# A change to a kernel

A Trainium2 kernel in Tile. Each change is traced through the code before it is run; then its result is given, and at the end why.

## The inputs

From the reference program:

~~~python
D_MODEL = 1024
BATCH = 1
SEQ = 256
DEPTH = 2
GRID_W = 64
CTX_LEN = 256
HEAD_DIM = 64
ATTN_HEADS = 8
ATTN_WIDTH = ATTN_HEADS * HEAD_DIM
LRU_WIDTH = D_MODEL // 2
LRU_BLOCKS = 8
LRU_BLOCK = LRU_WIDTH // LRU_BLOCKS
LRU_C = 8.0
CONV_W = 4
NA_KH = 8
NA_KW = 16
MIX_WIDTH = ATTN_WIDTH + LRU_WIDTH
IN_COLS = 3 * ATTN_WIDTH + 2 * LRU_WIDTH
SPLITS = (ATTN_WIDTH, 2 * ATTN_WIDTH, 3 * ATTN_WIDTH, 3 * ATTN_WIDTH + LRU_WIDTH)
D_FF = 3584
N_EXPERTS = 8
TOP_K = 2
N_DENSE = (DEPTH + 1) // 2
N_MOE = DEPTH // 2
EPS = 1e-6
NEG_INF = -1e30
kernel_name = 'hybrid_natten_rglru_moe_dit'
_drawn_inputs = setup_inputs
def setup_inputs(seed: int = 0) -> dict:
    key = jax.random.key(seed)
    ks = jax.random.split(key, 28)
    f32 = jnp.float32
    D = D_MODEL
    def nrm(k, shape, s):
        return jax.random.normal(k, shape, f32) * s
    u = jax.random.uniform(ks[17], (DEPTH, 2, LRU_WIDTH), f32, 0.9, 0.999)
    a0 = u ** (1.0 / LRU_C)
    lam = jnp.log(a0) - jnp.log1p(-a0)
    return {
        'x': nrm(ks[0], (BATCH, SEQ, D), 1.0),
        'c': nrm(ks[1], (BATCH, D), 1.0),
        'ctx': nrm(ks[2], (BATCH, CTX_LEN, D), 1.0),
        'c_ctx': nrm(ks[3], (D,), 1.0),
        'ada_w': nrm(ks[4], (DEPTH, D, 6 * D), 0.3 * D ** -0.5),
        'ada_b': nrm(ks[5], (DEPTH, 6 * D), 0.02),
        'mix_norm_g': 1.0 + nrm(ks[6], (DEPTH, D), 0.05),
        'ffn_norm_g': 1.0 + nrm(ks[7], (DEPTH, D), 0.05),
        'w_in': nrm(ks[8], (DEPTH, D, IN_COLS), D ** -0.5),
        'w_out': nrm(ks[9], (DEPTH, MIX_WIDTH, D), MIX_WIDTH ** -0.5),
        'na_rpb': nrm(ks[10], (DEPTH, ATTN_HEADS, 2 * NA_KH - 1, 2 * NA_KW - 1), 0.02),
        'conv_w': nrm(ks[11], (DEPTH, CONV_W, LRU_WIDTH), CONV_W ** -0.5),
        'conv_b': nrm(ks[12], (DEPTH, LRU_WIDTH), 0.02),
        'lru_wa': nrm(ks[13], (DEPTH, 2, LRU_BLOCKS, LRU_BLOCK, LRU_BLOCK), LRU_BLOCK ** -0.5),
        'lru_ba': nrm(ks[14], (DEPTH, 2, LRU_WIDTH), 0.02),
        'lru_wx': nrm(ks[15], (DEPTH, 2, LRU_BLOCKS, LRU_BLOCK, LRU_BLOCK), LRU_BLOCK ** -0.5),
        'lru_bx': nrm(ks[16], (DEPTH, 2, LRU_WIDTH), 0.02),
        'lru_lam': lam,
        'ffn_w1': nrm(ks[18], (N_DENSE, D, D_FF), D ** -0.5),
        'ffn_w3': nrm(ks[19], (N_DENSE, D, D_FF), D ** -0.5),
        'ffn_w2': nrm(ks[20], (N_DENSE, D_FF, D), D_FF ** -0.5),
        'moe_router': nrm(ks[21], (N_MOE, D, N_EXPERTS), D ** -0.5),
        'moe_router_b': nrm(ks[22], (N_MOE, N_EXPERTS), 0.01),
        'moe_w1': nrm(ks[23], (N_MOE, N_EXPERTS, D, D_FF), D ** -0.5),
        'moe_w3': nrm(ks[24], (N_MOE, N_EXPERTS, D, D_FF), D ** -0.5),
        'moe_w2': nrm(ks[25], (N_MOE, N_EXPERTS, D_FF, D), D_FF ** -0.5),
        'final_g': 1.0 + nrm(ks[26], (D,), 0.05),
    }
def setup_inputs(seed=0):
    import zlib
    import numpy as np
    out = dict(_drawn_inputs(seed))
    spreads = {}
    factors = {'mix_norm_g': 3.781,
     'ffn_norm_g': 3.251,
     'na_rpb': 44.048,
     'lru_ba': 8.0,
     'lru_bx': 8.0,
     'moe_router_b': 17.211}
    for name, (base, spread) in spreads.items():
        noise = np.random.default_rng([zlib.crc32(name.encode()), seed]).standard_normal(out[name].shape)
        drawn = base * np.exp(spread * noise) if base else spread * noise
        out[name] = __import__('jax').numpy.asarray(drawn.astype(out[name].dtype))
    for name, factor in factors.items():
        out[name] = (out[name] * factor).astype(out[name].dtype)
    return out
~~~

## The kernel

This version passes the check below. Parts that the changes do not touch are left out, as marked.

~~~python
from contextlib import ExitStack
import numpy as np
import concourse.bass as bass
import concourse.tile as tile
from concourse import mybir
F32 = mybir.dt.float32
F32R = mybir.dt.float32r
I32 = mybir.dt.int32
U32 = mybir.dt.uint32
AF = mybir.ActivationFunctionType
ALU = mybir.AluOpType
AX = mybir.AxisListType
PSUM = bass.MemoryType.PSUM
P = 128
D = 1024
ND = D // P
NCTX = 256
NLAT = 256
T = NCTX + NLAT
DEPTH = 2
HEADS = 8
HD = 64
GW = 64
KH, KW = 8, 16
ROWS = NLAT // GW
LRU = 512
NLT = LRU // P
FF = 3584
NF = FF // P
NG = 4
GF = NF // NG
NE = 8
SLOTS = 128
EPS = 1e-6
NEG = -1e30
# ... lines 36 to 44 left out
K_UT = K_ID + P
K_IO = K_UT + P
K_MASK = K_IO + P
K_SEL = K_MASK + GW
K_N = K_SEL + 4
def constants():
# ... lines 51 to 56 left out
    cs = np.clip(cc - KW // 2, 0, GW - KW)
    ok = (cc[None, :] >= cs[:, None]) & (cc[None, :] < cs[:, None] + KW)
    k[:, K_MASK:K_MASK + GW] = np.tile(np.where(ok, 0.0, NEG), (2, 1))
# ... lines 60 to 64 left out
def layout(i):
# ... lines 66 to 71 left out
    cols = [np.stack([pt(f["c_ctx"]), pt(f["c"][0])], -1).reshape(P, -1)]
# ... lines 73 to 83 left out
    o["adaw"] = con(f["ada_w"].reshape(DEPTH, 4, 2, P, 6, D).transpose(0, 4, 1, 3, 2, 5)).reshape(DEPTH, 6, 4, P, 2048)
    o["w_in"] = con(f["w_in"].reshape(DEPTH, ND, P, 10, 2, P).transpose(0, 3, 2, 4, 1, 5)).reshape(DEPTH, 10, P, 2048)
    wv = f["w_in"][:, :, 1024:1536].reshape(DEPTH, ND, P, 2, 256).transpose(0, 3, 2, 1, 4)
    o["w_in"][:, 4:6] = wv.reshape(DEPTH, 2, P, 2048)
    o["w_out"] = con(f["w_out"].reshape(DEPTH, ND, P, 4, 2, P).transpose(0, 3, 2, 4, 1, 5)).reshape(DEPTH, 4, P, 2048)
    lw = np.zeros((DEPTH, P, 2, 2, NLT, P), np.float32)
    for g, n in enumerate(("lru_wa", "lru_wx")):
        w = f[n].reshape(DEPTH, 2, NLT, 2, HD, HD).transpose(0, 3, 4, 1, 2, 5)
        for s in range(2):
            lw[:, s * HD:(s + 1) * HD, :, g, :, s * HD:(s + 1) * HD] = w[:, s]
    o["lruw"] = lw.reshape(DEPTH, P, 2048)
    r2, c, s, k = np.meshgrid(np.arange(2), np.arange(GW), np.arange(6), np.arange(GW), indexing="ij")
    dr = s - 2 - r2 + KH - 1
    dc = np.clip(k - c, -(KW - 1), KW - 1) + KW - 1
    b = f["na_rpb"][:, :, dr.reshape(P, 6, GW), dc.reshape(P, 6, GW)]
    o["bias"] = con(b.transpose(0, 2, 1, 3, 4)).reshape(DEPTH, P, HEADS * 6 * GW)
    up = np.stack([f["ffn_w1"][0], f["ffn_w3"][0]])
    o["ffn_up"] = con(up.reshape(2, ND, P, NF, P).transpose(3, 2, 0, 1, 4)).reshape(NF, P, 2048)
    o["ffn_dn"] = con(f["ffn_w2"][0].reshape(NG, GF, P, 4, 2, P).transpose(0, 3, 2, 4, 1, 5)).reshape(NG, 4, P, GF * 256)
    up = np.stack([f["moe_w1"][0], f["moe_w3"][0]], 1)
    o["moe_up"] = con(up.reshape(NE, 2, 2, 4, P, 7, 512).transpose(0, 5, 1, 2, 4, 3, 6)).reshape(NE, 28, P, 2048)
    o["moe_dn"] = con(f["moe_w2"][0].reshape(NE, 14, 2, P, D).transpose(0, 1, 3, 2, 4)).reshape(NE, 14, P, 2048)
    o["rows"] = con(np.stack([f["ada_b"][1, 5 * D:], f["final_g"]]))
# ... lines 107 to 113 stand in the diff
class Trunk:
    def __init__(self, ctx, tc, a, out, dump=None):
# ... lines 116 to 129 stand in the diff
        return t
    def split_chunk(self, src, n=2048):
        nc = self.nc
        raw = self.load(src, n)
        m = n // 2
        out = []
        for i in range(2):
            hi = self.wpool.tile([P, 1024], F32R, tag="hi", name=self.nm("hi"), bufs=NHI)
            lo = self.wpool.tile([P, 1024], F32R, tag="lo", name=self.nm("lo"), bufs=NHI)
            r = raw[:, i * m:(i + 1) * m]
            nc.scalar.activation(hi[:, :m], r, AF.Copy)
            nc.vector.tensor_sub(lo[:, :m], r, hi[:, :m])
            out.append((hi, lo))
        return out
# ... lines 144 to 150 stand in the diff
        mm(out, lhsT=l[0], rhs=r[1], start=False, stop=False)
        mm(out, lhsT=l[1], rhs=r[0], start=False, stop=stop)
    def split_act(self, src, n=512):
        hi, lo = self.t2k(F32R, "ah"), self.t2k(F32R, "al")
        self.nc.scalar.activation(hi[:, :n], src, AF.Copy)
        self.nc.vector.tensor_sub(lo[:, :n], src, hi[:, :n])
        return hi, lo
    def setup(self):
        nc, tc, a, ctx = self.nc, self.tc, self.a, self.ctx
        cp = self.cp
        self.small = cp.tile([P, S_N], F32, name="small")
        nc.sync.dma_start(self.small, a["small"])
        self.k = cp.tile([P, K_N], F32, name="k")
        self.ident = self.k[:, K_ID:K_ID + P]
# ... lines 165 to 171 stand in the diff
        self.ones = cp.tile([P, P], F32, name="ones")
        nc.vector.memset(self.ones, 1.0)
        self.epst = cp.tile([P, 1], F32, name="epst")
        nc.vector.memset(self.epst, EPS)
        self.sT = cp.tile([P, ND, 32], F32, name="sT")
        nc.gpsimd.memset(self.sT, 0.0)
        nc.scalar.activation(self.sT[:, :, 0:2], self.small[:, S_C:S_C + 2 * ND].rearrange("p (d s) -> p d s", s=2), AF.Silu)
        self.ada = [cp.tile([P, 6, ND, 2], F32, name=f"ada{l}") for l in range(DEPTH)]
        self.gs = [cp.tile([P, 2, ND, 2], F32, name=f"gs{l}") for l in range(DEPTH)]
        self.adab = self.small[:, S_ADAB:S_MG].rearrange("p (l j d) -> p l j d", l=DEPTH, j=6)
        self.g2row = cp.tile([P, D], F32, name="g2row")
        self.lru_par()
    def lru_par(self):
        nc, cp = self.nc, self.cp
# ... lines 186 to 189 left out
        t = [cp.tile(shp, F32, name=f"lam{i}") for i in range(5)]
        v.scalar_tensor_tensor(t[0], lam, -1.0, lam, ALU.mult, ALU.max)
        nc.scalar.activation(t[1], t[0], AF.Exp, scale=-1.0)
        v.tensor_scalar(t[2], t[1], 2.0, None, ALU.add)
# ... lines 194 to 197 left out
        for c in (9, 7, 5, 3, 1):
            v.tensor_mul(t[3], t[3], t[2])
            v.tensor_scalar(t[3], t[3], 1.0 / c, None, ALU.add)
        v.tensor_mul(t[3], t[3], t[1])
        v.tensor_scalar(t[4], lam, -1.0, 0.0, ALU.mult, ALU.max)
        v.scalar_tensor_tensor(t[4], t[3], 2.0, t[4], ALU.mult, ALU.add)
        self.sp4 = cp.tile(shp, F32, name="sp4")
        self.sp4n = cp.tile(shp, F32, name="sp4n")
        v.tensor_scalar(self.sp4, t[4], 4.0, None, ALU.mult)
        v.tensor_scalar(self.sp4n, t[4], -4.0, None, ALU.mult)
        self.hb = cp.tile([P, DEPTH, NLT, 4], F32, name="hb")
        v.tensor_scalar(self.hb, lp[:, :, :, 5:9], 0.5, None, ALU.mult)
    def ada_steps(self, l, js):
        nc = self.nc
        for j in js:
            acc = None
            for kc in range(4):
                raw = self.load(self.a["adaw"][l, j, kc])
                if acc is None:
                    acc = self.bank("T")
                for kk in range(2):
                    for n in range(2):
                        q = kk * 2 + n
                        nc.tensor.matmul(acc[32 * q:32 * q + 32, :], lhsT=self.sT[:, kc * 2 + kk, :],
# ... lines 222 to 228 stand in the diff
                    for i in range(4):
                        nc.tensor.matmul(ptv[:, :, i, :], lhsT=rows[:, i * P:(i + 1) * P],
                                         rhs=self.sel, start=True, stop=True)
                    nc.vector.tensor_tensor(self.ada[l][:, j], pt[:, :16].rearrange("p (d s) -> p d s", s=2),
                                            self.adab[:, l, j, :, None].to_broadcast([P, ND, 2]), ALU.add)
                    if j in (1, 4):
                        o = S_MG if j == 1 else S_FG
                        g = self.small[:, o + l * ND:o + (l + 1) * ND][:, :, None].to_broadcast([P, ND, 2])
                        nc.vector.scalar_tensor_tensor(self.gs[l][:, j // 4], self.ada[l][:, j], 1.0, g, ALU.add, ALU.mult)
                    if l == 1 and j == 5:
                        self.g2_rows(rows)
                yield
    def g2_rows(self, rows):
        nc = self.nc
        nc.sync.dma_start(self.g2row, self.a["rows"][0].partition_broadcast(P))
        for n in range(2):
            pb = self.bank("T")
            nc.tensor.matmul(pb, lhsT=self.sel[:, n * 2 + 1:n * 2 + 2].to_broadcast([P, P]), rhs=rows, start=True, stop=True)
            g = self.g2row[:, n * 512:(n + 1) * 512]
            nc.vector.tensor_tensor(g, pb, g, ALU.add)
    def norm_stat(self, t0):
        nc = self.nc
        n = T - t0
        ss = self.bank("T")
        for d in range(ND):
            sq = self.t2k(nm="sq")
            nc.scalar.activation(sq[:, :n], self.hT[d][:, t0:], AF.Square)
            nc.tensor.matmul(ss[:, :n], lhsT=self.ones, rhs=sq[:, :n], start=d == 0, stop=d == ND - 1)
        y0, y2, v = self.t2k(nm="y0"), self.t2k(nm="y2"), self.t2k(nm="v")
        nc.scalar.activation(y0[:, :n], ss[:, :n], AF.Abs_reciprocal_sqrt, scale=1.0 / D, bias=self.epst[:, 0:1])
        nc.vector.tensor_scalar(v[:, :n], ss[:, :n], -0.5 / D, -0.5 * EPS, ALU.mult, ALU.add)
        nc.scalar.activation(y2[:, :n], y0[:, :n], AF.Square)
# ... lines 261 to 283 stand in the diff
            h = self.hT[d][:, s * NCTX:(s + 1) * NCTX]
            self.nc.vector.scalar_tensor_tensor(h, src[:, s * NCTX - t0:(s + 1) * NCTX - t0], self.ada[l][:, g, d, s:s + 1], h,
                                                ALU.mult, ALU.add)
    def first(self, srcs, at, n, t0, evac):
        halves = [h for s in srcs for h in (self.split_chunk(s) if isinstance(s, bass.AP) else s)]
        ps = [self.bank("acc" if i < 3 else "S") for i in range(len(halves))]
        for k in range(ND):
            w = slice(k * P, (k + 1) * P)
            for p, (hi, lo) in zip(ps, halves):
                self.mm3(p[:, :n], (hi[:, w], lo[:, w]), (at[k][0][:, t0:t0 + n], at[k][1][:, t0:t0 + n]), k == 0, k == ND - 1)
        for i, p in enumerate(ps):
            evac(i, p[:, :n])
    def proj(self, l, mc, at, t0, evac):
        n = T - t0
        for m, (hi, lo) in enumerate(self.split_chunk(self.a["w_in"][l, mc])):
            ps = self.bank()
            for k in range(ND):
                w = slice(k * P, (k + 1) * P)
                self.mm3(ps[:, :n], (hi[:, w], lo[:, w]), (at[k][0][:, t0:], at[k][1][:, t0:]), k == 0, k == ND - 1)
# ... lines 303 to 305 left out
    def proj_v(self, l, mc, at, vt):
        ch = self.split_chunk(self.a["w_in"][l, mc])
        for tt in range(4):
            ps = self.bank()
            for k in range(ND):
                hi, lo = ch[k // 4]
                w = slice(k % 4 * 256, (k % 4 + 1) * 256)
                t = slice(tt * P, (tt + 1) * P)
                self.mm3(ps[:, :256], (at[k][0][:, t], at[k][1][:, t]), (hi[:, w], lo[:, w]), k == 0, k == ND - 1)
                if k % 4 == 3:
                    yield
            self.nc.scalar.activation(vt[tt][:, (mc % 2) * 256:(mc % 2) * 256 + 256], ps[:, :256], AF.Copy)
    def conv(self, l, t, ps):
# ... lines 319 to 321 left out
        u = self.t2k(nm="u")
        uv = u.rearrange("p (s c) -> p s c", s=2)
        nc.scalar.activation(u, ps, AF.Identity, scale=par(1), bias=par(4))
        for j, (o, i) in ((0, (slice(1, None), slice(0, NCTX - 1))), (2, (slice(0, NCTX - 1), slice(1, None))),
                          (3, (slice(0, NCTX - 2), slice(2, None)))):
            nc.vector.scalar_tensor_tensor(uv[:, :, o], pv[:, :, i], par(j), uv[:, :, o], ALU.mult, ALU.add)
        return u
    def gates(self, l, t, u, lw):
        nc = self.nc
        st = []
        for d in range(2):
# ... lines 333 to 339 stand in the diff
            a_, q = self.t2k(nm="a"), self.t2k(nm="q")
# ... lines 341 to 349 stand in the diff
        return st
    def scan(self, st, ys):
        nc = self.nc
        for t, d, a_, m, iu in st:
            nc.scalar.activation(m, m, AF.Sqrt, scale=0.25)
        for t, d, a_, m, iu in st:
            nc.vector.tensor_mul(iu, iu, m)
            if d == 0:
                y = self.t2k(nm="yf")
                nc.vector.tensor_tensor_scan(y, a_, iu, 0.0, ALU.mult, ALU.add)
                ys[t] = y
            else:
                yb = self.t2k(nm="yb")
                nc.vector.tensor_tensor_scan(yb[:, NCTX - 1::-1], a_[:, NCTX - 1::-1], iu[:, NCTX - 1::-1], 0.0, ALU.mult, ALU.add)
                nc.vector.tensor_tensor_scan(yb[:, :NCTX - 1:-1], a_[:, :NCTX - 1:-1], iu[:, :NCTX - 1:-1], yb[:, 0:1], ALU.mult, ALU.add)
                nc.vector.tensor_add(ys[t], ys[t], yb)
    def attn(self, l, hts, t0, q, k, v, bias, mix, fill):
        nc = self.nc
        n = T - t0
        units = [(ht, qt, hh) for ht in hts for qt in range(t0 // P, 4) for hh in range(2)]
        sm, po = {}, {}
        def scores(u):
# ... lines 372 to 376 left out
            S = self.bank("S")
            nc.tensor.matmul(S[:, :w], lhsT=q[ht][r, qt * P - t0:(qt + 1) * P - t0], rhs=k[ht][r, :w], start=True, stop=True)
            mx = self.stat.tile([P, 4], F32, tag="mx", name=self.nm("mx"))
# ... lines 380 to 385 left out
            nc.scalar.activation(p[:, :w], S[:, :w], AF.Exp, bias=mx[:, 1:2] if lat else mx[:, 0:1], scale=-1.0,
                                 accum_out=mx[:, 2:3])
# ... lines 388 to 390 left out
        def turn(u):
            w = 4 * P if u[1] >= 2 else 2 * P
            p = sm[u]
            tp = self.bank("T")
# ... lines 395 to 399 left out
        def weigh(ua, ub):
            ht, qt, _ = ua
# ... lines 402 to 404 left out
            for kt in range(nk):
                for hh, u in enumerate((ua, ub)):
                    h = ht * 2 + hh
                    nc.tensor.matmul(po[ht][hh * HD:(hh + 1) * HD, qt * P - t0:(qt + 1) * P - t0],
                                     lhsT=v[kt][:, h * HD:(h + 1) * HD], rhs=sm[u][:, kt * P:(kt + 1) * P],
                                     start=kt == 0, stop=kt == nk - 1, tile_position=(0, hh * HD))
            if qt == 3:
                mix[ht] = self.split_act(po[ht][:, :n], n)
        m = len(units)
        for i in range(m + LAG + 4):
            if i < m:
                scores(units[i])
            j = i - LAG
            if 0 <= j < m:
                turn(units[j])
            j -= 2
# ... lines 421 to 440 stand in the diff
        def ev_q(t, ps):
            qT[t] = self.t2k(nm="q")
            nc.scalar.activation(qT[t][:, :n], ps, AF.Copy, scale=-(HD ** -0.5))
        def run(g):
            for _ in g:
                pass
        run(self.proj(l, 2, at, 0, ev_k))
        filler(4)
        st = self.gates(l, 0, us[0], lw) + self.gates(l, 1, us[1], lw)
        run(self.proj(l, 0, at, t0, ev_q))
# ... lines 451 to 463 stand in the diff
            bias.append(b)
        mix = [None] * ND
        def ev_g(t, ps):
            g = self.t2k(nm="g")
            nc.scalar.activation(g[:, :n], ps, AF.Gelu_apprx_tanh)
            nc.vector.tensor_mul(g[:, :n], g[:, :n], ys[t][:, t0:])
            mix[4 + t] = self.split_act(g[:, :n], n)
        def chain(*gs):
            for g in gs:
                yield from g
        for i, fl in enumerate((chain(self.proj(l, 3, at, 0, ev_k), self.proj(l, 1, at, t0, ev_q), self.proj_v(l, 5, at, vt)),
                                chain(self.proj(l, 8, at, t0, ev_g), self.proj(l, 9, at, t0, ev_g)))):
            nf = (FILL[l][i])
            self.attn(l, (2 * i, 2 * i + 1), t0, qT, kT, vt, bias, mix, lambda: [next(fl, None) for _ in range(nf)])
            run(fl)
        for c in range(4):
            for m, (hi, lo) in enumerate(self.split_chunk(self.a["w_out"][l, c])):
                ps = self.bank()
                for k in range(ND):
                    w = slice(k * P, (k + 1) * P)
                    self.mm3(ps[:, :n], (hi[:, w], lo[:, w]), (mix[k][0][:, :n], mix[k][1][:, :n]), k == 0, k == ND - 1)
                self.resid(l, 2, c * 2 + m, ps, t0)
# ... lines 486 to 492 stand in the diff
                s = self.t2k(nm="s")
                nc.scalar.activation(s, h1, AF.Silu)
                nc.vector.tensor_mul(s, s, h3)
                gt.append(self.split_act(s))
            for f in range(GF):
                src = self.a["ffn_up"][g * GF + f]
                if g == 0 and f == 0:
                    h = []
                    self.first([src, self.a["ffn_up"][1]], a2, T, 0, lambda i, ps: h.append(ps))
                    glu(h[0], h[1])
                    glu(h[2], h[3])
                elif g > 0 or f > 1:
                    h = []
                    for i, (hi, lo) in enumerate(self.split_chunk(src)):
                        ps = self.bank(("acc", "S")[i])
                        for k in range(ND):
                            w = slice(k * P, (k + 1) * P)
                            self.mm3(ps, (hi[:, w], lo[:, w]), a2[k], k == 0, k == ND - 1)
                        h.append(ps)
                    glu(*h)
                filler(1)
            for c in range(4):
                for m, (hi, lo) in enumerate(self.split_chunk(self.a["ffn_dn"][g, c], GF * 256)):
                    ps = self.bank()
                    for f in range(GF):
                        w = slice(f * P, (f + 1) * P)
                        self.mm3(ps, (hi[:, w], lo[:, w]), gt[f], f == 0, f == GF - 1)
                    self.resid(0, 5, c * 2 + m, ps, 0)
# ... lines 521 to 532 stand in the diff
        io8 = self.k[:, K_IO:K_IO + NE]
        for t in range(2):
            ts = slice(t * P, (t + 1) * P)
            pl = self.bank("S")
            for d in range(ND):
                nc.tensor.matmul(pl[:, :NE], lhsT=a2[d][:, ts], rhs=rt[:, d], start=d == 0, stop=d == ND - 1)
            lg = mp.tile([P, NE], F32, tag="lg", name=self.nm("lg"))
            v.tensor_add(lg, pl[:, :NE], rb)
            mx = mp.tile([P, 8], F32, tag="mx8", name=self.nm("mx8"))
            ix = mp.tile([P, 8], U32, tag="ix8", name=self.nm("ix8"))
            v.max(mx, lg)
            v.max_index(ix, mx, lg)
            fi = mp.tile([P, 8], F32, tag="fi8", name=self.nm("fi8"))
            v.tensor_copy(fi, ix)
            w = mp.tile([P, 4], F32, tag="wt", name=self.nm("wt"))
            v.tensor_sub(w[:, 0:1], mx[:, 1:2], mx[:, 0:1])
            nc.scalar.activation(w[:, 1:2], w[:, 0:1], AF.Exp)
            v.tensor_scalar(w[:, 2:3], w[:, 1:2], 1.0, None, ALU.add)
            v.reciprocal(w[:, 2:3], w[:, 2:3])
            v.tensor_mul(w[:, 3:4], w[:, 1:2], w[:, 2:3])
            m2 = mp.tile([P, NE], F32, tag="m2", name=self.nm("m2"))
            g2 = mp.tile([P, NE], F32, tag="g2", name=self.nm("g2"))
            v.tensor_scalar(m2, io8, fi[:, 1:2], None, ALU.is_equal)
            v.scalar_tensor_tensor(self.msk[:, t], io8, fi[:, 0:1], m2, ALU.is_equal, ALU.add)
            v.tensor_scalar(g2, m2, w[:, 3:4], None, ALU.mult)
            v.tensor_sub(m2, self.msk[:, t], m2)
            v.scalar_tensor_tensor(self.gate[:, t], m2, w[:, 2:3], g2, ALU.mult, ALU.add)
        pr = self.bank("S")
        ut = self.k[:, K_UT:K_UT + P]
        nc.tensor.matmul(pr[:, :NE], lhsT=ut, rhs=self.msk[:, 0], start=True, stop=True)
        nc.tensor.matmul(pr[:, NE:2 * NE], lhsT=self.ones, rhs=self.msk[:, 0], start=True, stop=False)
        nc.tensor.matmul(pr[:, NE:2 * NE], lhsT=ut, rhs=self.msk[:, 1], start=False, stop=True)
        nc.tensor.matmul(pr[:, 2 * NE:3 * NE], lhsT=self.ones, rhs=self.msk[:, 0], start=True, stop=False)
        nc.tensor.matmul(pr[:, 2 * NE:3 * NE], lhsT=self.ones, rhs=self.msk[:, 1], start=False, stop=True)
# ... lines 567 to 624 stand in the diff
                ps = self.bank(("acc", "S")[j])
                for kc in range(2):
                    ch = self.split_chunk(src(fc * 4 + j * 2 + kc))
                    for kk in range(4):
# ... lines 629 to 672 stand in the diff
        ga = lambda e: self.gather(col(self.msk, e), col(self.gate, e), col(self.rank, e))
        nxt = ga(0)
        for e in range(NE):
            xe, ogt = nxt
            g = self.expert_up(lambda c: self.a["moe_up"][e, c], xe)
            if e + 1 < NE:
# ... lines 679 to 727 stand in the diff
            self.ffn(filler)
            filler(24)
            self.dump("h2", self.hT)
# ... lines 731 to 737 stand in the diff
def kernel(**inputs):
    import concourse.bacc as bacc
    from concourse.bass_utils import run_bass_kernel_spmd
    nc = bacc.Bacc("TRN2", target_bir_lowering=False, num_devices=1)
    lay = layout(inputs)
    arrays, a = {}, {}
    for name in _INS:
        arrays[f"in_{name}_dram"] = lay[name]
        a[name] = nc.dram_tensor(f"in_{name}_dram", lay[name].shape, mybir.dt.from_np(lay[name].dtype), kind="ExternalInput").ap()
    out = nc.dram_tensor("out_0_dram", (NLAT, D), F32, kind="ExternalOutput").ap()
    with tile.TileContext(nc) as tc, ExitStack() as ctx:
        Trunk(ctx, tc, a, out).build()
    r = run_bass_kernel_spmd(nc, [arrays], core_ids=[0])
    return r.results[0]["out_0_dram"].reshape(1, NLAT, D)
~~~

## The check

Each version is built for the chip and then run in the instruction-level simulator with its race detector on. The run must end, and the outputs must be finite and agree with the reference within bounds. A version can fail by a data race, a semaphore race, a deadlock, NaN or inf, wrong values, a read of memory that it has not written, or a refusal by the build. The simulator fills memory that was never written with NaN and refuses most reads of bytes that still belong to an earlier tile. Tile gives a tile its slot at its first write; tiles of one tag take their slots in the order in which the code first writes them, while other ready work may be reordered; a deadlock over slots is found when the kernel is built. The race detector takes semaphore waits and drains, with what follows from them, as order. Queue order serves between TensorE's matmuls and transposes, except in the row-tile case below; on another engine it does not order a compute instruction's write after an earlier compute instruction's read, whatever the distance. It also counts as data races, when nothing orders them, two engines on one PSUM bank and 32-partition quadrant, reads included; two matmuls from different row tiles of one tiling mode into one bank and quadrant; and two Pool instructions in which different Q7 cores both read or both write the same 16 partitions, the cores being counted from each operand's start partition. A wait on an engine's compute instruction covers its earlier compute instructions. Most reads of SBUF or PSUM bytes last written under another tensor's name are refused, padding included.

## Change 1, to the kernel above

~~~diff
--- before.py
+++ after.py
@@ -107,7 +107,7 @@
     o["rb"] = con(f["moe_router_b"])
     o["consts"] = constants()
     return o
-RAW, RAW2, BIG, NHI = 3, 4, 44, 4
+RAW, RAW2, BASE, NHI = 6, 3, 44, 4
 LAG = 2
 FILL = ((1, 1), (2, 2))
 BANKS = {"acc": 3, "S": 3, "T": 2}
@@ -116,14 +116,14 @@
         self.tc, self.nc, self.a, self.out, self.ctx = tc, tc.nc, a, out, ctx
         self.dump = dump or (lambda *_: None)
         self.n = self.nload = 0
-        self.mp = None
+        self.late = None
     def nm(self, s):
         self.n += 1
         return f"{s}{self.n}"
     def load(self, src, n=2048):
         self.nload += 1
-        if self.mp is not None and self.nload % (RAW + RAW2) >= RAW:
-            t = self.mp.tile([P, 2048], F32, tag="raw2", name=self.nm("raw"), bufs=RAW2)
+        if self.late is not None and self.nload % (RAW + RAW2) >= RAW:
+            t = self.late.tile([P, 2048], F32, tag="raw2", name=self.nm("raw"), bufs=RAW2)
         else:
             t = self.wpool.tile([P, 2048], F32, tag="raw", name=self.nm("raw"), bufs=RAW)
         self.nc.sync.dma_start(t[:, :n], src)
@@ -144,7 +144,7 @@
     def bank(self, tag="acc"):
         return self.psum.tile([P, 512], F32, tag=tag, name=self.nm("ps"), bufs=BANKS[tag])
     def t2k(self, dt=F32, nm="t"):
-        return self.big.tile([P, 512], dt, tag="t2k", name=self.nm(nm))
+        return self.base.tile([P, 512], dt, tag="t2k", name=self.nm(nm), bufs=BASE)
     def mm3(self, out, l, r, start, stop):
         mm = self.nc.tensor.matmul
         mm(out, lhsT=l[0], rhs=r[0], start=start, stop=False)
@@ -165,7 +165,7 @@
         self.sel = self.k[:, K_SEL:K_SEL + 4]
         self.hT = []
         for d in range(ND):
-            t = self.ph.tile([P, T], F32, name=f"hT{d}")
+            t = self.top.tile([P, T], F32, name=f"hT{d}")
             nc.sync.dma_start(t, a["hT0"][d])
             self.hT.append(t)
         nc.sync.dma_start(self.k, a["consts"])
@@ -222,7 +222,7 @@
                                          rhs=raw[:, kk * D + n * 512:kk * D + n * 512 + 512], start=kc == 0, stop=kc == 3,
                                          tile_position=(0, 32 * q))
                 if kc == 3:
-                    rows = self.cp.tile([P, 512], F32, tag="adarows", name=self.nm("rows"), bufs=2)
+                    rows = self.t2k(nm="rows")
                     nc.scalar.activation(rows, acc, AF.Copy)
                     pt = self.bank("T")
                     ptv = pt[:, :16].rearrange("p (n i s) -> p n i s", n=2, s=2)
@@ -261,23 +261,33 @@
         nc.vector.tensor_mul(v[:, :n], v[:, :n], y2[:, :n])
         nc.vector.scalar_tensor_tensor(v[:, :n], v[:, :n], 1.5, y0[:, :n], ALU.add, ALU.mult)
         return v
-    def normed(self, rs, d, t0):
-        x = self.t2k(nm="xn")
-        self.nc.vector.tensor_mul(x[:, :T - t0], self.hT[d][:, t0:], rs[:, :T - t0])
-        return x
-    def modulate(self, l, which, t0, xs=None, split=True):
-        nc = self.nc
-        n = T - t0
-        if xs is None:
-            rs = self.norm_stat(t0)
+    def scaled(self, l, which, t0, rs, d):
+        m = self.t2k(nm="xn")
+        for s in range(t0 // NCTX, 2):
+            c = slice(s * NCTX - t0, (s + 1) * NCTX - t0)
+            self.nc.vector.scalar_tensor_tensor(m[:, c], self.hT[d][:, s * NCTX:(s + 1) * NCTX], self.gs[l][:, which, d, s:s + 1],
+                                                rs[:, c], ALU.mult, ALU.mult)
+        return m
+    def modulate(self, l, which, t0, rs, split=True):
+        nc = self.nc
         outs = []
+        nxt = self.scaled(l, which, t0, rs, 0)
         for d in range(ND):
-            x = xs[d] if xs is not None else self.normed(rs, d, t0)
-            for s in range(t0 // NCTX, 2):
-                c = slice(s * NCTX - t0, (s + 1) * NCTX - t0)
-                nc.vector.tensor_scalar(x[:, c], x[:, c], self.gs[l][:, which, d, s:s + 1], self.ada[l][:, 3 * which, d, s:s + 1],
-                                        ALU.mult, ALU.add)
-            outs.append(self.split_act(x[:, :n], n) if split else x)
+            m = nxt
+            hi = self.t2k(F32R if split else F32, "ah")
+            cs = [(s, slice(s * NCTX - t0, (s + 1) * NCTX - t0)) for s in range(t0 // NCTX, 2)]
+            sh = self.ada[l][:, 3 * which, d]
+            for s, c in cs:
+                nc.scalar.activation(hi[:, c], m[:, c], AF.Identity, bias=sh[:, s:s + 1])
+            if d + 1 < ND:
+                nxt = self.scaled(l, which, t0, rs, d + 1)
+            if not split:
+                outs.append(hi)
+                continue
+            lo = self.t2k(F32R, "al")
+            for s, c in cs:
+                nc.vector.scalar_tensor_tensor(lo[:, c], m[:, c], sh[:, s:s + 1], hi[:, c], ALU.add, ALU.subtract)
+            outs.append((hi, lo))
         return outs
     def resid(self, l, g, d, src, t0):
         for s in range(t0 // NCTX, 2):
@@ -333,7 +343,7 @@
             th = []
             for g in range(2):
                 ps = self.bank("S")
-                nc.tensor.matmul(ps, lhsT=lw[d * 2 + g][:, t * P:(t + 1) * P], rhs=u, start=True, stop=True)
+                nc.tensor.matmul(ps, lhsT=lw[:, (d * 2 + g) * 512 + t * P:(d * 2 + g) * 512 + (t + 1) * P], rhs=u, start=True, stop=True)
                 x = self.t2k(nm="th")
                 nc.scalar.activation(x, ps, AF.Tanh, scale=0.5, bias=self.hb[:, l, t, g * 2 + d:g * 2 + d + 1])
                 th.append(x)
@@ -341,9 +351,9 @@
             sp, spn = self.sp4[:, l, t, d:d + 1], self.sp4n[:, l, t, d:d + 1]
             nc.scalar.activation(a_, th[0], AF.Exp, scale=spn, bias=spn)
             nc.scalar.activation(q, th[0], AF.Tanh, scale=sp, bias=sp)
-            m = self.t2k(nm="m")
-            nc.gpsimd.tensor_mul(m, a_, a_)
-            nc.vector.scalar_tensor_tensor(m, m, 1.0, q, ALU.add, ALU.mult)
+            m = q
+            nc.gpsimd.tensor_mul(th[0], a_, a_)
+            nc.vector.scalar_tensor_tensor(m, th[0], 1.0, q, ALU.add, ALU.mult)
             iu = th[1]
             nc.vector.scalar_tensor_tensor(iu, th[1], 1.0, u, ALU.add, ALU.mult)
             st.append((t, d, a_, m, iu))
@@ -421,20 +431,17 @@
             if j >= 0 and j % 2 and j < m:
                 weigh(units[j - 1], units[j])
             fill()
-    def mixer(self, l, filler, xs=None, wx=None):
+    def mixer(self, l, filler, rs=None, wx=None):
         nc = self.nc
         t0 = 0 if l == 0 else NCTX
         n = T - t0
-        at = self.modulate(l, 0, 0, xs)
+        at = self.modulate(l, 0, 0, rs or self.norm_stat(0))
         us = [None] * NLT
         def ev_x(t, ps):
             us[t] = self.conv(l, t, ps)
         self.first(wx or [self.a["w_in"][l, 6], self.a["w_in"][l, 7]], at, T, 0, ev_x)
-        lw = [self.t2k(nm="lw") for _ in range(4)]
-        for i in range(4):
-            nc.sync.dma_start(lw[i], self.a["lruw"][l, :, i * 512:(i + 1) * 512])
+        lw = self.load(self.a["lruw"][l])
         kT, qT, ys = [None] * 4, [None] * 4, [None] * NLT
-        vt = [self.t2k(nm="v") for _ in range(4)]
         def ev_k(t, ps):
             kT[t] = self.t2k(nm="k")
             nc.scalar.activation(kT[t], ps, AF.Copy)
@@ -451,13 +458,14 @@
         self.scan(st, ys)
         filler(4)
         st = self.gates(l, 2, us[2], lw) + self.gates(l, 3, us[3], lw)
+        vt = [self.t2k(nm="v") for _ in range(4)]
         run(self.proj_v(l, 4, at, vt))
         self.scan(st, ys)
         filler(4)
         bias = []
         mk = self.k[:, None, K_MASK:K_MASK + GW].to_broadcast([P, 6, GW])
         for h in range(HEADS):
-            b = self.t2k(nm="bias")
+            b = self.top.tile([P, 6 * GW], F32, tag="bias", name=self.nm("bias"), bufs=4)
             nc.sync.dma_start(b[:, :6 * GW], self.a["bias"][l, :, h * 6 * GW:(h + 1) * 6 * GW])
             bv = b[:, :6 * GW].rearrange("p (s c) -> p s c", c=GW)
             nc.vector.scalar_tensor_tensor(bv, bv, -1.0, mk, ALU.mult, ALU.subtract)
@@ -486,7 +494,7 @@
             filler(1)
     def ffn(self, filler):
         nc = self.nc
-        a2 = self.modulate(0, 1, 0)
+        a2 = self.modulate(0, 1, 0, self.norm_stat(0))
         for g in range(NG):
             gt = []
             def glu(h1, h3):
@@ -521,12 +529,12 @@
     def route(self):
         nc, mp = self.nc, self.cp
         v = nc.vector
-        a2 = self.modulate(1, 1, NCTX, split=False)
+        a2 = self.modulate(1, 1, NCTX, self.norm_stat(NCTX), split=False)
         rt = self.small[:, S_RT:S_RT + ND * NE].rearrange("p (d e) -> p d e", e=NE)
         rb = mp.tile([P, NE], F32, name="rb")
         nc.sync.dma_start(rb, self.a["rb"][0].partition_broadcast(P))
-        self.Xh = [mp.tile([P, D], F32R, name=f"Xh{t}") for t in range(2)]
-        self.Xl = [mp.tile([P, D], F32R, name=f"Xl{t}") for t in range(2)]
+        self.Xh = [[self.t2k(F32R, "Xh") for _ in range(2)] for _ in range(2)]
+        self.Xl = [[self.t2k(F32R, "Xl") for _ in range(2)] for _ in range(2)]
         self.msk = mp.tile([P, 2, NE], F32, name="msk")
         self.gate = mp.tile([P, 2, NE], F32, name="gate")
         self.rank = mp.tile([P, 2, NE], F32, name="rank")
@@ -567,58 +575,59 @@
         v.tensor_copy(self.rank.rearrange("p t e -> p (t e)"), pr[:, :2 * NE])
         self.rank2 = mp.tile([P, 2, NE], F32, name="rank2")
         v.tensor_scalar(self.rank2, self.rank, -float(SLOTS), None, ALU.add)
-        self.cnt = mp.tile([P, NE + 1], I32, name="cnt")
-        cf = mp.tile([P, NE + 1], F32, name="cntf")
-        v.tensor_copy(cf[:, :NE], pr[:, 2 * NE:3 * NE])
-        v.tensor_reduce(cf[:, NE:], cf[:, :NE], AX.X, ALU.max)
-        v.tensor_copy(self.cnt, cf)
+        self.cnt = mp.tile([P, NE], F32, name="cnt")
+        v.tensor_copy(self.cnt, pr[:, 2 * NE:3 * NE])
+        big = mp.tile([P, NE + 1], F32, name="bigc")
+        v.tensor_scalar(big[:, :NE], self.cnt, float(SLOTS), None, ALU.is_gt)
+        v.tensor_reduce(big[:, NE:], big[:, :NE], AX.X, ALU.add)
+        self.nover = mp.tile([P, 1], I32, name="nover")
+        v.tensor_copy(self.nover, big[:, NE:])
         for t in range(2):
             for hf in range(2):
                 tp = self.bank("T")
                 for i in range(4):
                     nc.tensor.transpose(tp[:, i * P:(i + 1) * P], a2[hf * 4 + i][:, t * P:(t + 1) * P], self.ident)
-                c = slice(hf * 512, (hf + 1) * 512)
-                nc.scalar.activation(self.Xh[t][:, c], tp, AF.Copy)
-                v.tensor_sub(self.Xl[t][:, c], tp, self.Xh[t][:, c])
-        self.hn = [mp.tile([P, D], F32, name=f"hn{t}") for t in range(2)]
+                nc.scalar.activation(self.Xh[t][hf], tp, AF.Copy)
+                v.tensor_sub(self.Xl[t][hf], tp, self.Xh[t][hf])
+        self.hn = [[self.t2k(nm="hn") for _ in range(2)] for _ in range(2)]
         for t in range(2):
             for hf in range(2):
                 tp = self.bank("T")
                 for i in range(4):
                     nc.tensor.transpose(tp[:, i * P:(i + 1) * P], self.hT[hf * 4 + i][:, NCTX + t * P:NCTX + (t + 1) * P], self.ident)
-                nc.scalar.activation(self.hn[t][:, hf * 512:(hf + 1) * 512], tp, AF.Copy)
+                nc.scalar.activation(self.hn[t][hf], tp, AF.Copy)
     def gather(self, msk, gate, rank):
-        nc, mp = self.nc, self.mp
+        nc, cp = self.nc, self.cp
         iot = self.k[:, K_IO:K_IO + P]
         oh, tp = [], self.bank("S")
         for t in range(2):
-            o = mp.tile([P, SLOTS], F32R, tag="oh", name=self.nm("oh"), bufs=4)
-            og = mp.tile([P, SLOTS], F32, tag="og", name=self.nm("og"), bufs=2)
+            o = cp.tile([P, SLOTS], F32R, tag="oh", name=self.nm("oh"), bufs=2)
+            og = cp.tile([P, SLOTS], F32, tag="og", name=self.nm("og"), bufs=2)
             nc.vector.tensor_scalar(o, iot, rank[t], msk[t], ALU.is_equal, ALU.mult)
             nc.vector.tensor_scalar(og, iot, rank[t], gate[t], ALU.is_equal, ALU.mult)
             nc.tensor.transpose(tp[:, t * P:(t + 1) * P], og, self.ident)
             oh.append(o)
-        ogt = mp.tile([P, 2 * P], F32, tag="ogt", name=self.nm("ogt"), bufs=2)
+        ogt = cp.tile([P, 2 * P], F32, tag="ogt", name=self.nm("ogt"), bufs=2)
         nc.scalar.activation(ogt, tp[:, :2 * P], AF.Copy)
         xe = []
         for part, X in enumerate((self.Xh, self.Xl)):
-            x = mp.tile([P, ND, SLOTS], F32R, tag="xe", name=self.nm("xe"), bufs=4)
+            xs = []
             for hf in range(2):
                 ps = self.bank("S")
                 for i in range(4):
-                    d = hf * 4 + i
                     for t in range(2):
-                        nc.tensor.matmul(ps[:, i * P:(i + 1) * P], lhsT=X[t][:, d * P:(d + 1) * P], rhs=oh[t], start=t == 0, stop=t == 1)
-                xv = x[:, hf * 4:hf * 4 + 4].rearrange("p i s -> p (i s)")
+                        nc.tensor.matmul(ps[:, i * P:(i + 1) * P], lhsT=X[t][hf][:, i * P:(i + 1) * P], rhs=oh[t], start=t == 0, stop=t == 1)
+                x = self.t2k(F32R, "xe")
                 if part == 0:
-                    nc.scalar.activation(xv, ps, AF.Copy)
+                    nc.scalar.activation(x, ps, AF.Copy)
                 else:
-                    nc.vector.tensor_copy(xv, ps)
-            xe.append(x)
-        return xe, ogt
+                    nc.vector.tensor_copy(x, ps)
+                xs += [x[:, i * P:(i + 1) * P] for i in range(4)]
+            xe.append(xs)
+        return list(zip(*xe)), ogt
     def expert_up(self, src, xe):
-        nc, mp = self.nc, self.mp
-        gh, gl = [], []
+        nc = self.nc
+        gt = []
         for fc in range(7):
             h = []
             for j in range(2):
@@ -629,44 +638,38 @@
                         k = kc * 4 + kk
                         hi, lo = ch[kk // 2]
                         w = slice(kk % 2 * 512, (kk % 2 + 1) * 512)
-                        self.mm3(ps, (xe[0][:, k], xe[1][:, k]), (hi[:, w], lo[:, w]), k == 0, k == ND - 1)
+                        self.mm3(ps, xe[k], (hi[:, w], lo[:, w]), k == 0, k == ND - 1)
                 h.append(ps)
-            s = mp.tile([P, 512], F32, tag="s", name=self.nm("s"), bufs=3)
+            s = self.t2k(nm="s")
             nc.scalar.activation(s, h[0], AF.Silu)
             nc.vector.tensor_mul(s, s, h[1])
             tp = self.bank("S")
             for i in range(4):
                 nc.tensor.transpose(tp[:, i * P:(i + 1) * P], s[:, i * P:(i + 1) * P], self.ident)
-            a = mp.tile([P, 4, SLOTS], F32R, tag="gh", name=self.nm("gh"), bufs=8)
-            b = mp.tile([P, 4, SLOTS], F32R, tag="gl", name=self.nm("gl"), bufs=8)
-            nc.scalar.activation(a.rearrange("p i s -> p (i s)"), tp, AF.Copy)
-            nc.vector.tensor_sub(b.rearrange("p i s -> p (i s)"), tp, a.rearrange("p i s -> p (i s)"))
-            gh.append(a)
-            gl.append(b)
-        return gh, gl
-    def expert_down(self, src, g):
-        nc, mp = self.nc, self.mp
+            a, b = self.split_act(tp)
+            gt += [(a[:, i * P:(i + 1) * P], b[:, i * P:(i + 1) * P]) for i in range(4)]
+        return gt
+    def expert_down(self, src, gt):
         py = [self.bank("T"), self.bank("T")]
         for c in range(14):
             for ff, (hi, lo) in enumerate(self.split_chunk(src(c))):
                 f = c * 2 + ff
-                l = (g[0][f // 4][:, f % 4], g[1][f // 4][:, f % 4])
                 for hf in range(2):
                     w = slice(hf * 512, hf * 512 + 512)
-                    self.mm3(py[hf], l, (hi[:, w], lo[:, w]), f == 0, f == NF - 1)
-        y = mp.tile([P, D], F32, tag="y", name=self.nm("y"), bufs=2)
+                    self.mm3(py[hf], gt[f], (hi[:, w], lo[:, w]), f == 0, f == NF - 1)
+        ys = []
         for hf in range(2):
-            c = slice(hf * 512, (hf + 1) * 512)
-            nc.vector.tensor_mul(y[:, c], py[hf], self.g2row[:, c])
-        return y
-    def scatter(self, y, ogt):
+            y = self.t2k(nm="y")
+            self.nc.vector.tensor_mul(y, py[hf], self.g2row[:, hf * 512:(hf + 1) * 512])
+            ys.append(y)
+        return ys
+    def scatter(self, ys, ogt):
         nc = self.nc
         for hf in range(2):
-            c = slice(hf * 512, (hf + 1) * 512)
             for t in range(2):
                 ps = self.bank("acc")
-                nc.tensor.matmul(ps, lhsT=ogt[:, t * P:(t + 1) * P], rhs=y[:, c], start=True, stop=True)
-                h = self.hn[t][:, c]
+                nc.tensor.matmul(ps, lhsT=ogt[:, t * P:(t + 1) * P], rhs=ys[hf], start=True, stop=True)
+                h = self.hn[t][hf]
                 nc.vector.tensor_add(h, h, ps)
     def moe(self):
         col = lambda x, e: [x[:, t, e:e + 1] for t in range(2)]
@@ -679,49 +682,68 @@
                 nxt = ga(e + 1)
             y = self.expert_down(lambda c: self.a["moe_dn"][e, c], g)
             self.scatter(y, ogt)
-        tc, nc = self.tc, self.nc
-        most = nc.values_load(self.cnt[0:1, NE:NE + 1], min_val=0, max_val=NLAT)
-        with tc.If(most > SLOTS):
-            for e in range(NE):
-                n = nc.values_load(self.cnt[0:1, e:e + 1], min_val=0, max_val=NLAT)
-                with tc.If(n > SLOTS):
-                    xe, ogt = self.gather(col(self.msk, e), col(self.gate, e), col(self.rank2, e))
-                    g = self.expert_up(lambda c: self.a["moe_up"][e, c], xe)
-                    y = self.expert_down(lambda c: self.a["moe_dn"][e, c], g)
-                    self.scatter(y, ogt)
+        self.rest()
+    def rest(self):
+        tc, nc, cp, v = self.tc, self.nc, self.cp, self.nc.vector
+        n = nc.values_load(self.nover[0:1, 0:1], min_val=0, max_val=2 * NLAT // (SLOTS + 1))
+        with tc.For_i(0, n, 1):
+            mx = cp.tile([P, 8], F32, name="omx")
+            ix = cp.tile([P, 8], U32, name="oix")
+            fi = cp.tile([P, 8], F32, name="ofi")
+            ei = cp.tile([P, 1], I32, name="oei")
+            sel = cp.tile([P, NE], F32, name="osel")
+            keep = cp.tile([P, NE], F32, name="okeep")
+            v.max(mx, self.cnt)
+            v.max_index(ix, mx, self.cnt)
+            v.tensor_copy(fi, ix)
+            v.tensor_copy(ei, fi[:, 0:1])
+            v.tensor_scalar(sel, self.k[:, K_IO:K_IO + NE], fi[:, 0:1], None, ALU.is_equal)
+            v.tensor_scalar(keep, sel, -1.0, 1.0, ALU.mult, ALU.add)
+            v.tensor_mul(self.cnt, self.cnt, keep)
+            cols = []
+            for nm, x in (("om", self.msk), ("og_", self.gate), ("or", self.rank2)):
+                t = cp.tile([P, 2, NE], F32, name=nm)
+                r = cp.tile([P, 2, 1], F32, name=nm + "r")
+                v.tensor_tensor(t, x, sel[:, None, :].to_broadcast([P, 2, NE]), ALU.mult)
+                v.tensor_reduce(r, t, AX.X, ALU.add)
+                cols.append([r[:, i] for i in range(2)])
+            e = nc.values_load(ei[0:1, 0:1], engines=[mybir.EngineType.SP], min_val=0, max_val=NE - 1)
+            src = lambda w: lambda c: self.a[w][bass.ds(e, 1), c].rearrange("o p n -> (o p) n")
+            xe, ogt = self.gather(*cols)
+            y = self.expert_down(src("moe_dn"), self.expert_up(src("moe_up"), xe))
+            self.scatter(y, ogt)
     def final(self):
-        nc, mp = self.nc, self.mp
-        fg = mp.tile([P, D], F32, name="fg")
-        nc.sync.dma_start(fg, self.a["rows"][1].partition_broadcast(P))
+        nc, cp = self.nc, self.cp
         for t in range(2):
-            h = self.hn[t]
-            sq = mp.tile([P, D], F32, tag="y", name=self.nm("sqf"), bufs=2)
-            st = mp.tile([P, 4], F32, tag="stf", name=self.nm("stf"), bufs=2)
-            nc.scalar.activation(sq, h, AF.Square, accum_out=st[:, 0:1])
-            nc.vector.tensor_scalar(st[:, 1:2], st[:, 0:1], 1.0 / D, EPS, ALU.mult, ALU.add)
-            nc.scalar.activation(st[:, 2:3], st[:, 1:2], AF.Sqrt)
-            nc.vector.reciprocal(st[:, 3:4], st[:, 2:3])
-            nc.vector.scalar_tensor_tensor(sq, h, st[:, 3:4], fg, ALU.mult, ALU.mult)
-            nc.sync.dma_start(self.out[t * P:(t + 1) * P, :], sq)
+            st = cp.tile([P, 6], F32, tag="stf", name=self.nm("stf"), bufs=2)
+            sq = [self.t2k(nm="o") for _ in range(2)]
+            for hf in range(2):
+                nc.scalar.activation(sq[hf], self.hn[t][hf], AF.Square, accum_out=st[:, hf:hf + 1])
+            nc.vector.tensor_add(st[:, 2:3], st[:, 0:1], st[:, 1:2])
+            nc.vector.tensor_scalar(st[:, 3:4], st[:, 2:3], 1.0 / D, EPS, ALU.mult, ALU.add)
+            nc.scalar.activation(st[:, 4:5], st[:, 3:4], AF.Sqrt)
+            nc.vector.reciprocal(st[:, 5:6], st[:, 4:5])
+            for hf in range(2):
+                nc.vector.scalar_tensor_tensor(sq[hf], self.hn[t][hf], st[:, 5:6], self.fg[hf], ALU.mult, ALU.mult)
+                nc.sync.dma_start(self.out[t * P:(t + 1) * P, hf * 512:(hf + 1) * 512], sq[hf])
     def build(self):
         tc, ctx = self.tc, self.ctx
         self.cp = ctx.enter_context(tc.tile_pool(name="const", bufs=1))
         self.psum = ctx.enter_context(tc.tile_pool(name="psum", bufs=1, space=PSUM))
         self.wpool = ctx.enter_context(tc.tile_pool(name="w", bufs=2))
+        self.base = ctx.enter_context(tc.tile_pool(name="base", bufs=1))
         steps = {}
         def filler(n):
             for _ in range(n):
                 next(steps["it"], None)
-        with tc.tile_pool(name="ph", bufs=1) as self.ph, tc.tile_pool(name="big", bufs=BIG) as self.big, \
-                tc.tile_pool(name="stat", bufs=4) as self.stat:
+        with tc.tile_pool(name="top", bufs=1) as self.top, tc.tile_pool(name="stat", bufs=4) as self.stat:
             self.setup()
             steps["it"] = self.ada_steps(0, (1, 0, 2, 4, 3, 5))
             rs = self.norm_stat(0)
-            xs = [self.normed(rs, d, 0) for d in range(ND)]
             filler(4)
             wx = [self.split_chunk(self.a["w_in"][0, c]) for c in (6, 7)]
             filler(4)
-            self.mixer(0, filler, xs, wx)
+            self.mixer(0, filler, rs, wx)
             filler(24)
             self.dump("h1", self.hT)
             steps["it"] = self.ada_steps(1, (1, 0, 2, 4, 3, 5))
@@ -731,7 +753,12 @@
             self.mixer(1, filler)
             self.dump("h3", self.hT)
             self.route()
-        self.mp = ctx.enter_context(tc.tile_pool(name="moe", bufs=2))
+        self.late = ctx.enter_context(tc.tile_pool(name="late", bufs=1))
+        self.fg = []
+        for hf in range(2):
+            t = self.t2k(nm="fg")
+            self.nc.sync.dma_start(t, self.a["rows"][1, hf * 512:(hf + 1) * 512].partition_broadcast(P))
+            self.fg.append(t)
         self.moe()
         self.final()
 _INS = ["hT0", "small", "consts", "adaw", "w_in", "w_out", "lruw", "bias", "ffn_up", "ffn_dn", "moe_up", "moe_dn", "rows", "rb"]
~~~

### Trace

1. The hunks, in order.
 - Constants: `raw` goes from 3 to 6 slots and `raw2` from 4 to 3. `t2k` keeps 44 slots of 2048 B, now in a pool that is never closed.
 - `load`: the pool is renamed `late`.
 - `hT` moves to pool `top`, and `rows` moves to `t2k`.
 - `modulate`: split into `scaled`, an Identity with bias, and a subtract.
 - `gates`: `lw` is one raw tile, `a_*a_` goes to `th[0]`, and `m` is `q`.
 - `mixer`: takes `rs`, allocates `vt` later, and gives `bias` its own tag with 4 slots.
 - `route`, `gather`, `expert_*`, `scatter`, `final`: `Xh`, `Xl`, `hn`, `xe`, `gh`/`gl`, `y`, `sq` and `fg` become [P,512] `t2k` tiles, and `oh` has 2 slots.
 - The `If` cascade becomes `For_i(0, n, 1)` with a register-indexed weight load.

2. Load rotation. `self.nload % 9 >= 6` sends 3 loads of 9 to `raw2` (3 slots) and 6 to `raw` (6 slots). Every weight raw tile is released after the two halves of `split_chunk`. `lw = self.load(self.a["lruw"][l])` stays alive until the second pair of `gates`. Between these come one w_in load, four filler loads, another w_in load and four filler loads: 10 loads on 5 remaining slots. Slots come from a free pool, so five recycle while one is held. Each of these 10 loads belongs to work that reads nothing made with `lw`.

3. `lw` index: `(d*2+g)*512 + t*P` has its maximum end at 3*512+3*128+128 = 2048. The DMA writes all 2048 columns, with the old column order.

4. `modulate` arithmetic. Old: (hT*rs)*gs + ada. New: m = (hT*gs)*rs, hi = round(m+sh), lo = (m+sh)-hi. For t0=0, s runs over 0 and 1, with c = 0:256 and 256:512. For t0=256 (route), s=1 gives c = 0:256, and both `hT[:,256:512]` and `rs[:,0:256]` are 256 wide. `sh[:, s:s+1]` is [P,1] F32. With split=False, `hi` is F32 and only its first 256 columns are written; route reads `a2[d][:, ts]` up to 256. `nxt` for d+1 is written before `lo` of d, so two `xn` tiles are alive; slot order is xn0, ah0, xn1, al0, and none of these writes needs a later slot. At `rs or self.norm_stat(0)` a tile object is tested for truth; no printed line gives it a false value, so the branch is expected to take `rs`.

5. `gates`: does `gpsimd.tensor_mul(th[0], a_, a_)` overwrite `th[0]` before the ACT reads finish? Exp and the second Tanh read `th[0]` on ScalarE, and Tile tracks WAR and emits the wait. The vector op then reads `th[0]` and `q` and writes `q` in place at equal addresses. The value (a²+1)*q is unchanged.

6. Bias slots: eight heads on four slots, all written before `attn`. Can the build deadlock? Head 4's DMA needs head 0's release, and the last reader of head 0 is in the first `attn`, which by its units (ht 0, 1) uses heads 0 to 3. Between them stand only the first-half scores, turns, weighs and projections, none of which needs bias 4. Bias no longer takes `t2k`, so no `t2k` first write queues behind bias 4. The DMA and its vector op are postponed while other ready work proceeds. The second `attn` reads 4 to 7 after the first has released 0 to 3. No cycle forms.

7. `t2k` count in mixer.
 - After `first`: 16 at + 4 us = 20. `k` adds 2, for 22.
 - First `gates`: 4 entries keeping a, q and th1 give 12, plus a passing th0: about 35. us0 and us1 go, leaving 32. q adds 2: 34.
 - `scan` frees 12 and adds 2 ys: 24.
 - Second `gates`: 24+12-2 = 34. vt makes 38, ys and yb about 41, perhaps one `rows`: 42, under 44. The scan then frees 12.
 - Attention starts from 16+2+2+4+4 = 28, where the old code had 8 bias tiles more, so it starts 8 lower.

8. `t2k` in moe: Xh 4, Xl 4, hn 4, fg 2 = 14. xe 4, gt 14, next xe 4, y 2 bring 38; s brings 39. The next expert's gt tiles wait for old ones that `expert_down` frees without new slots except y, which is written earlier in tag order. This closes. In ffn, 16 + 14 + s + a `rows` stays below 44.

9. `gather`: `oh` has 2 slots and each call writes two, both read by that call's matmuls; the next call waits on those. PSUM groups in a bank run one after another, t=0 start and t=1 stop, on disjoint columns. The Trainium skill's PSUM page says a start clears the bank's bits but not its data, so finished columns survive. `xe` becomes 8 (hi, lo) pairs; k=0..7 reads d = hf*4+i as before. `gt` has 28 pairs, f=0..27.

10. Space, in bytes, moe phase.
 - raw 49152, hi/lo 32768, base 90112, late 24576: 196608.
 - Const, rounded to 32: small about 1184 (its layout is partly left out), k 1824, ones 512, epst 32, sT 1024, ada 768, gs 256, g2row 4096, lam/sp4/hb about 576: 10272.
 - Route tiles about 640, oh/og/ogt 4096, loop tiles 480, stf 64: 15552.
 - Total 212160 against about 212,800. It fits by about 650 bytes, with the left-out layout as the uncertainty. Earlier phase: top is 16384+6144 plus a small stat, less than late if stat holds only `mx`-like tiles.

11. `rest`. `nover` counts experts above 128; counts sum to 512, so at most 3 = 512//129. `v.max(mx, self.cnt)` has 8 elements, all written. `max_index` gives the top expert and `sel` is one-hot; `self.cnt` loses it for the next trip. Ties yield one index each trip. rank2 covers slots 128..255, and a count never exceeds 256. `t` and `r` have names per `nm`, and `cp.tile(..., name=f"lam{i}")` already keeps five tiles alive under distinct names. `r[:, i]` is [P,1]. The register `e` is loaded on SP, where `nc.sync.dma_start` issues, and Tile orders the load after the vector write. `bass.ds(e,1), c` gives [1,P,2048], merged to [P,2048]. The loop barrier orders the trips' use of `cnt` and `hn`.

12. `final`: st columns 0..5 are each written before being read. The sum of two half sums over D equals the old sum. `sq[hf]` is rewritten in full and stored. `fg` is filled by DMA before use.

13. Weighing. No certain fault was met. The riskiest new accesses are the four-slot `bias` tag, closed by the first `attn(l, (2 * i, 2 * i + 1), ...)` using only heads 0 to 3, and the narrow space total. The dynamic loop is next, its operands legal as printed. The forecast is a pass, with the remaining doubt on a build refusal or a slot deadlock.

Verdict before the run: it passes the check (chance of passing: 78 in 100).

### Result

The version passed the check.

## Why change 1 passed

A near version deadlocked:

~~~text
DeadlockException: Deadlock detected!
Tile xe3507_16055 (needed by I-16017, BassTileConditionalBlock from kernel.py::685) is waiting for a slot of tag 't2k' of pool 'base' (bufs=44); only 14 of that tag's slots are held (by Xh1269_7077, Xh1270_7078, Xh1271_7079, Xh1272_7080, Xl1273_7081, Xl1274_7082, Xl1275_7083, Xl1276_7084, fg1306_7223, fg1307_7225, hn1298_7190, hn1299_7191, hn1300_7192, hn1301_7193), but this control-flow block can't start until as many are free as its body uses.
If the tiles on a line above must be live at the same time, raise bufs= for their tag or give some of them another tag.
  line 753, in kernel: with tile.TileContext(nc) as tc, ExitStack() as ctx:
~~~

From that version to this one (the hunks that bear on the fault; one other is left out):

~~~diff
--- before.py
+++ after.py
@@ -681,14 +683,34 @@
             y = self.expert_down(lambda c: self.a["moe_dn"][e, c], g)
             self.scatter(y, ogt)
-        tc, nc = self.tc, self.nc
-        most = nc.values_load(self.cnt[0:1, NE:NE + 1], min_val=0, max_val=NLAT)
-        with tc.If(most > SLOTS):
-            for e in range(NE):
-                n = nc.values_load(self.cnt[0:1, e:e + 1], min_val=0, max_val=NLAT)
-                with tc.If(n > SLOTS):
-                    xe, ogt = self.gather(col(self.msk, e), col(self.gate, e), col(self.rank2, e))
-                    g = self.expert_up(lambda c: self.a["moe_up"][e, c], xe)
-                    y = self.expert_down(lambda c: self.a["moe_dn"][e, c], g)
-                    self.scatter(y, ogt)
+        self.rest()
+    def rest(self):
+        tc, nc, cp, v = self.tc, self.nc, self.cp, self.nc.vector
+        n = nc.values_load(self.nover[0:1, 0:1], min_val=0, max_val=2 * NLAT // (SLOTS + 1))
+        with tc.For_i(0, n, 1):
+            mx = cp.tile([P, 8], F32, name="omx")
+            ix = cp.tile([P, 8], U32, name="oix")
+            fi = cp.tile([P, 8], F32, name="ofi")
+            ei = cp.tile([P, 1], I32, name="oei")
+            sel = cp.tile([P, NE], F32, name="osel")
+            keep = cp.tile([P, NE], F32, name="okeep")
+            v.max(mx, self.cnt)
+            v.max_index(ix, mx, self.cnt)
+            v.tensor_copy(fi, ix)
+            v.tensor_copy(ei, fi[:, 0:1])
+            v.tensor_scalar(sel, self.k[:, K_IO:K_IO + NE], fi[:, 0:1], None, ALU.is_equal)
+            v.tensor_scalar(keep, sel, -1.0, 1.0, ALU.mult, ALU.add)
+            v.tensor_mul(self.cnt, self.cnt, keep)
+            cols = []
+            for nm, x in (("om", self.msk), ("og_", self.gate), ("or", self.rank2)):
+                t = cp.tile([P, 2, NE], F32, name=nm)
+                r = cp.tile([P, 2, 1], F32, name=nm + "r")
+                v.tensor_tensor(t, x, sel[:, None, :].to_broadcast([P, 2, NE]), ALU.mult)
+                v.tensor_reduce(r, t, AX.X, ALU.add)
+                cols.append([r[:, i] for i in range(2)])
+            e = nc.values_load(ei[0:1, 0:1], engines=[mybir.EngineType.SP], min_val=0, max_val=NE - 1)
+            src = lambda w: lambda c: self.a[w][bass.ds(e, 1), c].rearrange("o p n -> (o p) n")
+            xe, ogt = self.gather(*cols)
+            y = self.expert_down(src("moe_dn"), self.expert_up(src("moe_up"), xe))
+            self.scatter(y, ogt)
     def final(self):
         nc, cp = self.nc, self.cp
~~~

The place where this version could most easily have broken is the 44-slot `t2k` tag at the overflow code. Fourteen slots are held across it: `Xh` 4, `Xl` 4, `hn` 4 and `fg` 2, the same 14 that the near version's message lists. That leaves 30.

The deciding rule comes from the message: a control-flow block "can't start until as many are free as its body uses". The near version put all eight experts inside `with tc.If(most > SLOTS):`. One expert first-writes 4 `xe`, 7 `s`, 14 `gt` and 2 `y` tiles, 27 in all. Eight would make 216. The message names `xe3507` and does not print the demand. It cannot be the bare sum, because the kernel before the change built with 56 `gh` tiles in the same block on 8 slots. A sum over the body capped at the tag's `bufs`, here 44 against 30 free, is likely, not shown.

Here `with tc.For_i(0, n, 1):` traces one expert body and picks the weights with `bass.ds(e, 1)`. Even counted tile by tile it needs 27, and 14 + 27 = 41 of 44. `self.nover` only supplies the trip count.

The kernel before the change had the same nested `If`, but its `xe`, `gh`, `gl`, `s` and `y` had tags of their own in pool `moe`, while `Xh`, `Xl` and `hn` were separate named tiles. No long-lived tile held slots of the body's tags.

On a chip. No chip run of this version is shown, and a pass in the simulator leaves that open.

The trace in hindsight. Step 8 came nearest: it counts the 14 held tiles correctly, but then closes `t2k` only for the unrolled experts. Step 11 checks the loop's values and operands and never asks how many free slots the block needs, so the main risk stayed open and was not closed by a stated line.

Step 2 has one slip that changes nothing: not every weight raw tile goes through `split_chunk`, since the `adaw` tiles that the filler loads are read by the matmuls of `ada_steps` directly. The byte sum recounts to 212160, leaving about 650.

Steps 6 and 7 lean on left-out `attn` lines, step 10 on the left-out layout and `stat` tiles, and step 4 on a guess about the truth value of `rs`. The pass settles that the build accepts the space, the four `bias` slots, `rs or self.norm_stat(0)` and the dynamic loop. It does not show how many overflow trips ran.

To carry over. When tiles used inside a Tile `If` or loop move to a tag that long-lived tiles which the block does not use (here `fg`) also hold, subtract those holders from `bufs` and compare the rest with what the whole block body uses, not with its one-expert working set.
